# A change to a kernel

A Trainium2 kernel in Tile. Each change is traced through the code before it is run; then its result is given, and at the end why.

## The inputs

From the reference program:

~~~python
D_MODEL = 1024
BATCH = 1
SEQ = 1024
DEPTH = 1
GRID_W = 64
CTX_LEN = 256
MIX_WIDTH = D_MODEL
POOL_WIDTH = MIX_WIDTH // 2
N_POOL_GROUPS = 4
POOL_GROUP_DIM = POOL_WIDTH // N_POOL_GROUPS
POOL_WINDOWS = (2, 4, 8, 16)
ATTN_WIDTH = MIX_WIDTH - POOL_WIDTH
N_HEADS = 8
HEAD_DIM = ATTN_WIDTH // N_HEADS
NA_KH = 8
NA_KW = 16
NA_QB = 16
NA_KB = 32
NA_NCB = GRID_W // NA_QB
D_FF = 4 * D_MODEL
N_MOD = 6
EPS = 1e-6
kernel_name = 'hybrid_pool_natten_dit_block'
_drawn_inputs = setup_inputs
def setup_inputs(seed: int = 0) -> dict:
    key = jax.random.key(seed)
    ks = jax.random.split(key, 17)
    D = D_MODEL
    nrm = jax.random.normal
    return {
        'x': nrm(ks[0], (BATCH, SEQ, D), jnp.float32),
        'c': nrm(ks[1], (BATCH, D), jnp.float32),
        'ctx': nrm(ks[2], (BATCH, CTX_LEN, D), jnp.float32),
        'c_ctx': nrm(ks[3], (D,), jnp.float32),
        'w_mod': nrm(ks[4], (DEPTH, D, N_MOD * D), jnp.float32) * (0.5 * D ** -0.5),
        'b_mod': nrm(ks[5], (DEPTH, N_MOD * D), jnp.float32) * 0.02,
        'g_pre_mix': 1.0 + 0.1 * nrm(ks[6], (DEPTH, D), jnp.float32),
        'g_post_mix': 1.0 + 0.1 * nrm(ks[7], (DEPTH, D), jnp.float32),
        'g_pre_mlp': 1.0 + 0.1 * nrm(ks[8], (DEPTH, D), jnp.float32),
        'g_post_mlp': 1.0 + 0.1 * nrm(ks[9], (DEPTH, D), jnp.float32),
        'w_in': nrm(ks[10], (DEPTH, D, POOL_WIDTH + 3 * ATTN_WIDTH), jnp.float32) * D ** -0.5,
        'pool_w': nrm(ks[11], (DEPTH, N_POOL_GROUPS, POOL_GROUP_DIM, POOL_GROUP_DIM), jnp.float32) * POOL_GROUP_DIM ** -0.5,
        'pool_scale': 1.0 + 0.1 * nrm(ks[12], (DEPTH, POOL_WIDTH), jnp.float32),
        'rpb': 0.1 * nrm(ks[13], (DEPTH, N_HEADS, 2 * NA_KH - 1, 2 * NA_KW - 1), jnp.float32),
        'w_out': nrm(ks[14], (DEPTH, MIX_WIDTH, D), jnp.float32) * MIX_WIDTH ** -0.5,
        'w_mlp_in': nrm(ks[15], (DEPTH, D, D_FF), jnp.float32) * D ** -0.5,
        'w_mlp_out': nrm(ks[16], (DEPTH, D_FF, D), jnp.float32) * D_FF ** -0.5,
    }
def setup_inputs(seed=0):
    import zlib
    import numpy as np
    out = dict(_drawn_inputs(seed))
    spreads = {}
    factors = {'rpb': 8.0}
    for name, (base, spread) in spreads.items():
        noise = np.random.default_rng([zlib.crc32(name.encode()), seed]).standard_normal(out[name].shape)
        drawn = base * np.exp(spread * noise) if base else spread * noise
        out[name] = __import__('jax').numpy.asarray(drawn.astype(out[name].dtype))
    for name, factor in factors.items():
        out[name] = (out[name] * factor).astype(out[name].dtype)
    return out
~~~

## The kernel

This version passes the check below. Parts that the changes do not touch are left out, as marked.

~~~python
from contextlib import ExitStack, contextmanager
import numpy as np
import concourse.bass as bass
import concourse.tile as tile
from concourse import mybir
from concourse.masks import make_identity
from concourse._compat import with_exitstack
F32 = mybir.dt.float32
F32R = mybir.dt.float32r
AF = mybir.ActivationFunctionType
ALU = mybir.AluOpType
PSUM = bass.MemoryType.PSUM
DRAM = bass.MemoryType.DRAM
P = 128
D = 1024
KT = D // P
SEQ = 1024
NT = SEQ // P
CTX = 256
GW = 64
NH = 8
HD = 64
KH, KW = 8, 16
ROWS = SEQ // GW
DFF = 4096
EPS = 1e-6
WINDOWS = (2, 4, 8, 16)
BIG = 3.0e38
QR, QC = 16, 8
NM = GW // QC
NLOC = 3 * P
NKEY = NLOC + CTX
TR, TC = 31, 31
ULEN = QR * TC - 7
def _mask_table():
    m = np.zeros((P, 2, 3, QR, QC), np.float32)
    kr, kc = np.arange(QR)[:, None], np.arange(QC)[None, :]
    for q in range(P):
        r, c = QR - 1 - q // QC, QC - 1 - q % QC
        rs = min(max(r - KH // 2, 0), ROWS - KH)
        for i in range(3):
            rel = QC * (i - 1) + kc - c
            row = (kr >= rs) & (kr < rs + KH) & (kc >= 0)
            m[q, 0, i] = np.where(row, 0.0, BIG)
            m[q, 1, i] = np.where(row & (rel >= -(KW // 2)) & (rel < KW // 2), 0.0, BIG)
    return m.reshape(P, 2 * NLOC)
def _edge_table():
    e = np.zeros((len(WINDOWS), 16), np.float32)
    for g, w in enumerate(WINDOWS):
        lo, hi = w // 2, w - 1 - w // 2
        for i in range(lo):
            e[g, i] = 1.0 / (i + hi + 1)
        for i in range(hi):
            t = SEQ - hi + i
            e[g, 8 + i] = 1.0 / (SEQ - (t - lo))
    return e.reshape(1, -1)
def _pick_table():
    e = np.zeros((P, 4), np.float32)
    for w in range(2):
        for v in range(2):
            e[32 * w + v, 2 * w + v] = e[64 + 32 * w + v, 2 * w + v] = 1.0
    return e
@with_exitstack
def hybrid_block(ctx, tc, x, ctx_in, w_mod, b_mod, gp1, gp2, w_in, pool_w, rpb, w_out, w1, w2, vectors,
                 mask, edge, out):
    nc = tc.nc
    sub, mul, add = ALU.subtract, ALU.mult, ALU.add
    const = ctx.enter_context(tc.tile_pool(name="const", bufs=1))
    wraw = ctx.enter_context(tc.tile_pool(name="wraw", bufs=4))
    whl = ctx.enter_context(tc.tile_pool(name="whl", bufs=8))
    act = ctx.enter_context(tc.tile_pool(name="act", bufs=33))
    small = ctx.enter_context(tc.tile_pool(name="small", bufs=1))
    dram = ctx.enter_context(tc.tile_pool(name="dram", bufs=1, space=DRAM))
    def cst(name, shape, dt=F32):
        return const.tile(shape, dt, tag=name, name=name)
    def sm(name, n, bufs=1):
        return small.tile([P, n], F32, tag=name.split("_")[0], name=name, bufs=bufs)
    def page(name, dt=F32):
        return act.tile([P, 1024], dt, tag="pg", name=name)
    @contextmanager
    def in_order(*engines):
        block = nc.cur_bb
        n = len(block.bb.instructions)
        last = {}
        yield last
        assert nc.cur_bb is block
        for i in block.bb.instructions[n:]:
            if i.engine in engines:
                if i.engine in last:
                    tc.add_manual_dep(i, last[i.engine].name,
                                      mybir.DependencyInfo(mybir.DependencyClass.NoSync, mybir.DependencyReason.DATA),
                                      reason="order")
                last[i.engine] = i
    tiles = lambda a: a.rearrange("(r m c) d -> m r c d", r=QR, m=NM)
    xg, og = tiles(x), tiles(out)
# ... lines 96 to 100 left out
    nc.vector.memset(nhalf, -0.5)
    def mean_square(junk, src, ms):
        nc.scalar.activation(junk, src, AF.Square, scale=D ** -0.5, accum_out=ms)
    def rsqrt_of(name, ms, more=None):
        v = sm(f"v{name}", 1, 4)
        if more is None:
            nc.vector.tensor_scalar_add(v, ms, EPS)
        else:
            nc.vector.scalar_tensor_tensor(v, ms, EPS, more, add, add)
        r = sm(f"r{name}", 1, 4)
        nc.gpsimd.tensor_tensor(r, v, nhalf, ALU.pow)
        return r
    def split(src, hi, lo):
        nc.scalar.copy(hi, src)
        nc.vector.tensor_tensor(lo, src, hi.bitcast(F32), sub)
    def load(name, src):
        raw = wraw.tile([P, 1024], F32, tag="raw", name=f"{name}w")
        nc.sync.dma_start(raw.rearrange("p (a b) -> p a b", b=src.shape[-1]), src)
        return raw
    def high_low(name, raw):
        hi = whl.tile([P, 1024], F32R, tag="hl", name=f"{name}h")
        lo = whl.tile([P, 1024], F32R, tag="hl", name=f"{name}l")
        split(raw, hi, lo)
        return hi, lo
    def weights(name, src):
        return high_low(name, load(name, src))
    def pair(w, kk, c0, n):
        return w[2 * kk * P : (2 * kk + 2) * P, c0 : c0 + n].rearrange("(a p) f -> p a f", p=P)
    def wk(w, k, lo, c, n):
        return w[k // 2][lo][:, (k % 2) * 512 + c : (k % 2) * 512 + c + n]
    def three(ps, ahi, alo, bhi, blo, first, last, more=False):
        nc.tensor.matmul(ps, ahi, bhi, start=first, stop=False, skip_group_check=more)
        nc.tensor.matmul(ps, ahi, blo, start=False, stop=False, skip_group_check=more)
        nc.tensor.matmul(ps, alo, bhi, start=False, stop=last, skip_group_check=more)
    def modulated(tmp, name, src, scale, shift, hi, lo, n, on_act=False):
        h = tmp.tile([P, 512], F32, tag="t", name=f"{name}t")
        if on_act:
            nc.scalar.activation(h[:, :n], src, AF.Identity, bias=shift, scale=scale)
            nc.scalar.copy(hi, h[:, :n])
        else:
            nc.scalar.activation(hi, src, AF.Identity, bias=shift, scale=scale)
            nc.vector.tensor_scalar(h[:, :n], src, scale, shift, mul, add)
        nc.vector.tensor_tensor(lo, h[:, :n], hi.bitcast(F32), sub)
    def mod_sum(name, c, alloc, sT):
        acc = alloc(f"acc{name}")
        nc.gpsimd.memset(acc, 0.0)
        nc.gpsimd.dma_start(acc[0:1, :], b_mod[c * D : (c + 1) * D].rearrange("(o d) -> o d", o=1))
        yield acc
        for k in range(KT):
            w = load(f"wm{name}_{k}", w_mod[k * P : (k + 1) * P, c * D : (c + 1) * D])
            nc.vector.scalar_tensor_tensor(acc, w, sT[:, k : k + 1], acc, mul, add)
            yield acc
    def mod_gate(name, acc, gp, bank):
        g = load(f"gp{name}", gp.rearrange("(o d) -> o d", o=1).to_broadcast([P, D]).rearrange("p (a b) -> p a b", a=2))
        for h in range(2):
            hs = slice(h * 512, (h + 1) * 512)
            ps = bank(f"pg{name}{h}")
            nc.tensor.matmul(ps, ones, acc[:, hs], start=True, stop=True)
            nc.vector.tensor_tensor(acc[:, hs], ps, g[:, hs], mul)
    def mod_column(name, acc, bank):
        ps = bank(f"pc{name}")
        for k in range(KT):
            nc.tensor.matmul(ps[:, k : k + 1], acc[:, k * P : (k + 1) * P], ones[:, 0:1], start=True, stop=True)
        return ps[:, :KT]
    sx = cst("sx", [P, KT])
    a2, s2 = cst("a2", [P, KT]), cst("s2", [P, KT])
    with tc.tile_pool(name="ps1", bufs=8, space=PSUM) as ps1, tc.tile_pool(name="tmp1", bufs=3) as tmp:
        def bank(name):
            return ps1.tile([P, 512], F32, tag="mm", name=name)
        def once(name, shape):
            return tmp.tile(shape, F32, tag=name, name=name, bufs=1)
        ET = mybir.EngineType
        startup = ExitStack()
        last = startup.enter_context(in_order(ET.PE, ET.Activation, ET.DVE, ET.SP))
# ... lines 175 to 177 left out
        g1c, g2c, pscol, pck = cols[:, 32:40], cols[:, 40:48], cols[:, 48:52], cols[:, 52:56]
        def token_tile(name, src):
            t = page(name)
            nc.sync.dma_start(t, src)
            return t
        def mod_load(q, kh, w):
            src = w_mod[:, w * D + q * 256 : w * D + (q + 1) * 256].rearrange("(h k p) f -> h p k f", p=P, h=2)
            t = page(f"wm{q}_{kh}_{w}")
            nc.sync.dma_start(t.rearrange("p (k f) -> p k f", k=4), src[kh])
            return t
# ... lines 188 to 204 left out
        def normalise(name, pages):
            jk = page(f"jk{name}")
            rs = []
            for i, t in enumerate(pages + [None]):
                if t is not None:
                    ms = sm(f"ms{name}_{i}", 1, 4)
                    mean_square(jk, t, ms)
                    rs.append(rsqrt_of(f"t{name}_{i}", ms))
                if i:
                    nc.vector.tensor_scalar_mul(pages[i - 1], pages[i - 1], rs[i - 1])
        def turned(name, pages, k):
            pt = bank(name)
            for i, t in enumerate(pages):
                nc.tensor.transpose(pt[:, i * P : (i + 1) * P], t[:, k * P : (k + 1) * P], ident)
            return pt
# ... lines 220 to 231 left out
        s1 = [cst(f"s1{v}", [P, KT]) for v in range(2)]
        def mod_rows(q):
            pm = bank(f"pm{q}")[:, :256]
            for k in range(KT):
                for w in range(2):
                    c = 2 * (k % 2) + w
                    o = (k % 4) * 256
                    nc.tensor.matmul(pm[32 * c : 32 * c + 32, :], sT[:, k, :], wm[q][k // 4][w][:, o : o + 256],
                                     start=(k < 2), stop=(k >= KT - 2))
            mr = tmp.tile([P, 256], F32, tag="mrow", name=f"mrow{q}", bufs=2)
            nc.scalar.copy(mr, pm)
            return mr
        def shift_scale(q, mr):
            pt = bank(f"pmt{q}")
            for j in range(2):
                nc.tensor.matmul(pt[:, 4 * j : 4 * j + 4], mr[:, j * P : (j + 1) * P], pck, start=True, stop=True)
            pv = pt[:, :8].rearrange("p (j w v) -> p w v j", w=2, v=2)
            hs = slice(2 * q, 2 * q + 2)
            for v in range(2):
                nc.vector.tensor_tensor(a1[v][:, hs], pv[:, 1, v], b_sc[:, hs], add)
                nc.vector.tensor_tensor(a1[v][:, hs], a1[v][:, hs], g1c[:, hs], mul)
                nc.vector.tensor_tensor(s1[v][:, hs], pv[:, 0, v], b_sh[:, hs], add)
        hx = [[None] * KT for _ in range(2)]
        def latent(b, k, src):
            h = page(f"hx{b}_{k}", F32R)
            modulated(tmp, f"hx{b}_{k}", src, a1[0][:, k : k + 1], s1[0][:, k : k + 1], h[:, :512], h[:, 512:], 512,
                      on_act=(b == 1))
            hx[b][k] = h
        def feature_group(ps, w, c, b, ks):
            for k in ks:
                h = hx[b][k]
                three(ps, wk(w, k, 0, c, P), wk(w, k, 1, c, P), h[:, :512], h[:, 512:], k == 0, k == KT - 1)
# ... lines 264 to 266 left out
        def quarter(q):
            wgt.append(high_low(f"wk{q}", raw_k[q]))
            return mod_rows(q)
# ... lines 270 to 302 left out
        def background(n=1):
            for _ in range(n):
                while rest:
                    try:
                        next(rest[0])
                        break
                    except StopIteration:
                        rest.pop(0)
        def mod_features(name, c, use):
            for acc in mod_sum(name, c, page, sx):
                yield
            use(mod_column(name, acc, bank))
        rest.append(mod_features("sh", 3, lambda p: nc.vector.tensor_copy(s2, p)))
        rest.append(mod_features("sc", 4, lambda p: nc.vector.scalar_tensor_tensor(a2, p, 1.0, g2c, add, mul)))
        def in_group(name, c0):
            return [weights(f"{name}{kk}", pair(w_in, kk, c0, 512)) for kk in range(KT // 2)]
        def token_group(ps, w, hk):
            for k in range(KT):
                hi, lo = hk(k)
                three(ps, hi, lo, wk(w, k, 0, 0, 512), wk(w, k, 1, 0, 512), k == 0, k == KT - 1)
# ... lines 323 to 344 left out
        for i in range(2):
# ... lines 346 to 350 left out
            for j in range(4):
                nc.tensor.transpose(pt[:, j * P : (j + 1) * P], kct[:, i, j * P : (j + 1) * P], ident)
            nc.scalar.copy(kcp.rearrange("p (j i t) -> p i j t", j=4, i=2)[:, i],
                               pt.rearrange("p (j t) -> p j t", j=4))
        kc = kcp.rearrange("p (j t) -> p j t", j=4)
        vp = [page(f"v{i}") for i in range(4)]
        for m in range(NM):
            ps = bank(f"pv{m}")
            token_group(ps, wgt, lat_tok(m // 4, m % 4))
            nc.scalar.copy(vp[m // 2][:, (m % 2) * 512 : (m % 2) * 512 + 512], ps)
            background()
        vb = [vp[m // 2][:, (m % 2) * 512 : (m % 2) * 512 + 512] for m in range(NM)]
        wgt = in_group("wu", 0)
        pwt = once("pwt", [P, 4, P])
        nc.sync.dma_start(pwt, pool_w.rearrange("g c d -> c g d"))
        edg = once("edg", [P, 4, 16])
        nc.sync.dma_start(edg, edge.rearrange("o (g e) -> o g e", g=4).to_broadcast([P, 4, 16]))
        yT, dT = [], []
        def pooled(g):
            up, w = yT[g], WINDOWS[g]
            lo, hi = w // 2, w - 1 - w // 2
            bufs = [page(f"sa{g}"), page(f"sb{g}")]
            cur, span, i = up, 1, 0
            while span < w:
                nxt = bufs[i % 2]
                i += 1
                n = SEQ - 2 * span + 1
                nc.vector.tensor_tensor(nxt[:, :n], cur[:, :n], cur[:, span : span + n], add)
                cur, span = nxt, 2 * span
            ed = tmp.tile([P, 16], F32, tag="ed", name=f"ed{g}", bufs=2)
            nc.vector.reduce_sum(ed[:, 0:1], up[:, 0 : hi + 1], axis=mybir.AxisListType.X)
            for q in range(1, lo):
                nc.vector.tensor_tensor(ed[:, q : q + 1], ed[:, q - 1 : q], up[:, hi + q : hi + q + 1], add)
            if hi:
                nc.vector.reduce_sum(ed[:, 7 + hi : 8 + hi], up[:, SEQ - 1 - lo : SEQ], axis=mybir.AxisListType.X)
            for q in range(hi - 2, -1, -1):
                t = SEQ - hi + q
                nc.vector.tensor_tensor(ed[:, 8 + q : 9 + q], ed[:, 9 + q : 10 + q], up[:, t - lo : t - lo + 1], add)
            dp = bufs[i % 2]
            nc.vector.scalar_tensor_tensor(dp[:, lo : SEQ - hi], cur[:, : SEQ - w + 1], 1.0 / w,
                                           up[:, lo : SEQ - hi], mul, sub)
            nc.vector.tensor_tensor(ed[:, :lo], ed[:, :lo], edg[:, g, :lo], mul)
            nc.vector.tensor_tensor(dp[:, :lo], ed[:, :lo], up[:, :lo], sub)
            if hi:
                nc.vector.tensor_tensor(ed[:, 8 : 8 + hi], ed[:, 8 : 8 + hi], edg[:, g, 8 : 8 + hi], mul)
                nc.vector.tensor_tensor(dp[:, SEQ - hi :], ed[:, 8 : 8 + hi], up[:, SEQ - hi :], sub)
            return dp
        def pool_out(g, dp):
            dv = dp.rearrange("p (r m c) -> p m r c", r=QR, m=NM)
            for b in range(2):
                ps = bank(f"py{g}_{b}")
                nc.tensor.matmul(ps, pwt[:, g, :], dv[:, 4 * b : 4 * b + 4], start=True, stop=True)
                nc.scalar.activation(yT[g][:, b * 512 : (b + 1) * 512], ps, AF.Identity, scale=pscol[:, g : g + 1])
        for g in range(4):
            up = page(f"u{g}")
            for b in range(2):
                ps = bank(f"pu{g}_{b}")
                feature_group(ps, wgt, g * P, b, range(KT))
                nc.scalar.copy(up.rearrange("p (r m c) -> p m r c", r=QR, m=NM)[:, 4 * b : 4 * b + 4],
                                   ps.rearrange("p (m r c) -> p m r c", m=4, r=QR))
                background()
            yT.append(up)
            dT.append(pooled(g))
            if g:
                pool_out(g - 1, dT[g - 1])
        background(99)
        wgt = in_group("wq", 512)
        qT = [[None] * 2 for _ in range(4)]
        for b in range(2):
            for j in range(4):
                ps = bank(f"pq{j}_{b}")
                feature_group(ps, wgt, j * P, b, range(KT))
                if b == 0 and j == 0:
                    pool_out(3, dT[3])
                if j % 2 == 0:
                    qp = page(f"q{b}_{j}")
                qT[j][b] = qp[:, (j % 2) * 512 : (j % 2) * 512 + 512]
                nc.scalar.activation(qT[j][b].rearrange("p (m t) -> p m t", t=P)[:, :, ::-1],
                                     ps.rearrange("p (m t) -> p m t", t=P), AF.Identity, scale=-(HD ** -0.5))
    mix = [[None] * 8 for _ in range(2)]
    with (
        tc.tile_pool(name="ps_s", bufs=2, space=PSUM) as ps_s,
        tc.tile_pool(name="ps_t", bufs=2, space=PSUM) as ps_t,
        tc.tile_pool(name="ps_o", bufs=2, space=PSUM) as ps_o,
        tc.tile_pool(name="att", bufs=1) as att,
    ):
        mskp = page("msk")[:, : 2 * NLOC]
        nc.sync.dma_start(mskp, mask)
        msk = mskp.rearrange("p (a i r c) -> p a i r c", a=2, i=3, r=QR)
        tabs = [[page(f"tab{i}{e}") for e in range(2)] for i in range(2)]
# ... lines 441 to 443 left out
        def tables(j):
            u = page(f"U{j}").rearrange("p (e t) -> p e t", e=2)
            for e in range(2):
                base = rpb.offset + (2 * j + e) * TR * TC
                nc.sync.dma_start(u[:, e, :ULEN], bass.AP(tensor=rpb.tensor, offset=base,
                                                                 ap=[[TC, QR], [1, QC], [1, ULEN]]))
            for e in range(2):
                uv = u[:, e, : QR * TC].rearrange("p (r c) -> p r c", c=TC)
                t = tabs[j % 2][e]
                for a, o in ((1, 0), (0, NKEY)):
                    for i in range(3):
                        nc.gpsimd.tensor_tensor(
                            t[:, o + i * P : o + (i + 1) * P].rearrange("p (r c) -> p r c", c=QC),
                            msk[:, a, i], uv[:, :, i * QC : (i + 1) * QC], sub)
        units = [(j, m) for j in range(4) for m in range(NM)]
        probs, least, sums, turns, outs = {}, {}, {}, {}, {}
        def scores(i):
            j, m = units[i]
            inner = 0 < m < NM - 1
            n = NKEY if inner else 4 * P
            o = 1 if m == 0 else 0
            q = qT[j][m // 4]
            cols = slice((m % 4) * P, (m % 4 + 1) * P)
            heads = [slice(e * HD, (e + 1) * HD) for e in range(2)]
            S = [ps_s.tile([P, 1024], F32, tag="S", name=f"S{j}_{m}_{e}") for e in range(2)]
            if inner:
                parts = ((128, kT[j][:, (m - 1) * P : (m + 2) * P]), (512, kc[:, j, :]))
            else:
                parts = ((0, kc[:, j, :]), (256, kT[j][:, (m + o - 1) * P : (m + o + 1) * P]))
            for c0, keys in parts:
                for e, hs in enumerate(heads):
                    nc.tensor.matmul(S[e][:, c0 : c0 + keys.shape[1]], q[hs, cols], keys[hs], start=True, stop=True)
            halves = lambda a: a.rearrange("p (a b) -> p a b", a=2)
            for e in range(2):
                t = tabs[j % 2][e]
                sp = att.tile([P, NKEY], F32, tag="sp", name=f"sp{j}_{m}_{e}", bufs=6)[:, :n]
                if inner:
                    s, bt, to = S[e][:, 128:768], t[:, :NKEY], sp
                else:
                    s, to = halves(S[e][:, 0:512]), halves(sp)
                    if o:
                        bt = halves(t[:, 2 * P : 8 * P])[:, :, P:]
                    else:
                        bt = halves(t[:, NLOC : NLOC + 512])
                nm = sm(f"nm_{i}_{e}", 1, 6)
                nc.vector.tensor_tensor_reduce(out=to, in0=s, in1=bt, scale=1.0, scalar=BIG, op0=add, op1=ALU.min,
                                               accum_out=nm)
                probs[i, e] = sp
                least[i, e] = nm
        def exps(i, e):
            su = sm(f"su_{i}_{e}", 1, 6)
            sp = probs[i, e]
            nc.scalar.activation(sp, sp, AF.Exp, bias=least[i, e], scale=-1.0, accum_out=su)
            sums[i, e] = su
        def shares(i):
            for e in range(2):
                ri = sm(f"ri_{i}_{e}", 1, 6)
                nc.vector.reciprocal(ri, sums[i, e])
                nc.vector.tensor_scalar_mul(probs[i, e], probs[i, e], ri)
        def turn(i, e):
            j, m = units[i]
            if e < 2:
                if e == 0:
                    turns[i] = [page(f"pt{i}").rearrange("p (e i t) -> p e i t", e=2, i=4), None]
                t = ps_t.tile([P, 512], F32, tag="T", name=f"T{i}_{e}")
                for c in range(4):
                    nc.tensor.transpose(t[:, c * P : (c + 1) * P], probs[i, e][:, c * P : (c + 1) * P], ident)
                nc.scalar.copy(turns[i][0][:, e], t.rearrange("p (i t) -> p i t", i=4))
            elif 0 < m < NM - 1:
                t = ps_t.tile([P, 512], F32, tag="T", name=f"T{i}_x")
                for e in range(2):
                    nc.tensor.transpose(t[:, e * P : (e + 1) * P], probs[i, e][:, 4 * P : 5 * P], ident)
                px = page(f"px{i}")[:, : 2 * P].rearrange("p (e t) -> p e t", e=2)
                nc.vector.tensor_copy(px, t[:, : 2 * P].rearrange("p (e t) -> p e t", e=2))
                turns[i][1] = px
        def values(i):
            j, m = units[i]
            b = m // 4
            if m % 4 == 0:
                outs[j, b] = ps_o.tile([P, 512], F32, tag="po", name=f"po{j}_{b}")
            po = outs[j, b]
            vc = [vcp[:, 0:512], vcp[:, 512:1024]]
            if 0 < m < NM - 1:
                vs = vb[m - 1 : m + 2] + vc
            else:
                o = 1 if m == 0 else 0
                vs = vc + vb[m + o - 1 : m + o + 1]
            pt, px = turns[i]
            for c, v in enumerate(vs):
                for e in range(2):
                    f = (2 * j + e) * HD
                    nc.tensor.matmul(po[e * HD : (e + 1) * HD, (m % 4) * P : (m % 4 + 1) * P], v[:, f : f + HD],
                                     pt[:, e, c] if c < 4 else px[:, e], start=(c == 0), stop=(c == len(vs) - 1))
            if m % 4 == 3:
                mp = page(f"mix{b}_{4 + j}", F32R)
                hi, lo = (mp[:, o : o + 512].rearrange("p (m t) -> p m t", t=P) for o in (0, 512))
                pv = po.rearrange("p (m t) -> p m t", t=P)[:, :, ::-1]
                nc.scalar.copy(hi, pv)
                nc.vector.tensor_tensor(lo, pv, hi.bitcast(F32), sub)
                mix[b][4 + j] = mp
        N = len(units)
        tables(0)
        gate1 = mod_sum("ga", 2, page, sx)
        with in_order(ET.PE, ET.Activation, ET.DVE):
            for i in range(N + 3):
                if i < N and units[i][1] == 2 and units[i][0] < 3:
                    tables(units[i][0] + 1)
                if i % 3 == 0:
                    G1 = next(gate1, None) or G1
                if i < N:
                    scores(i)
                for e in range(2):
                    if 1 < i <= N + 1:
                        turn(i - 2, e)
                    if i < N:
                        exps(i, e)
                if 0 < i <= N:
                    shares(i - 1)
                if i > 2:
                    values(i - 3)
                if 1 < i <= N + 1:
                    turn(i - 2, 2)
    with tc.tile_pool(name="ps2", bufs=8, space=PSUM) as ps2, tc.tile_pool(name="tmp2", bufs=4) as tmp:
        def bank(name):
            return ps2.tile([P, 512], F32, tag="mm", name=name)
        for g in range(4):
            for b in range(2):
                mp = page(f"mix{b}_{g}", F32R)
                split(yT[g][:, b * 512 : (b + 1) * 512], mp[:, :512], mp[:, 512:])
                mix[b][g] = mp
        mod_gate("a", G1, gp1, bank)
        order = (4, 5, 6, 0, 1, 2, 3, 7)
        ssm = [sm(f"ssm{h}", NT) for h in range(2)]
        mp1 = [page(f"mp1_{t}") for t in range(NT)]
        def out_group(h):
            wo = {kk: weights(f"wo{h}_{kk}", pair(w_out, kk, h * 512, 512)) for kk in (2, 3, 0, 1)}
            hs = slice(h * 512, (h + 1) * 512)
            for t in range(NT):
                b, i = t // 4, t % 4
                ps = bank(f"pw{h}_{t}")
                for n, k in enumerate(order):
                    mp = mix[b][k]
                    three(ps, mp[:, i * P : (i + 1) * P], mp[:, 512 + i * P : 512 + (i + 1) * P],
                          wk(wo, k, 0, 0, 512), wk(wo, k, 1, 0, 512), n == 0, n == 7)
                jk = tmp.tile([P, 512], F32, tag="t", name=f"jo{h}_{t}")
                mean_square(jk, ps, ssm[h][:, t : t + 1])
                nc.vector.tensor_tensor(mp1[t][:, hs], ps, G1[:, hs], mul)
                yield t
        for _ in out_group(0):
            pass
        x1d = [dram.tile([P, D], F32, tag=f"x1_{t}", name=f"x1_{t}") for t in range(NT)]
        tok = {}
        plain = {}
        def normal_pair(b, kp):
            f = page(f"nf{b}_{kp}")
            for o in range(2):
                k = 2 * kp + o
                pt = bank(f"px{b}_{k}")
                for i in range(4):
                    nc.tensor.transpose(pt[:, i * P : (i + 1) * P], mp1[4 * b + i][:, k * P : (k + 1) * P], ident)
                fo = f[:, o * 512 : (o + 1) * 512]
                if b and o:
                    nc.vector.tensor_scalar(fo, pt, a2[:, k : k + 1], s2[:, k : k + 1], mul, add)
                else:
                    nc.scalar.activation(fo, pt, AF.Identity, bias=s2[:, k : k + 1], scale=a2[:, k : k + 1])
            return f
        def token_part(name, kp, f):
            hi, lo = page(f"th{name}_{kp}", F32R), page(f"tl{name}_{kp}", F32R)
            split(f, hi, lo)
            tok[name, kp] = hi, lo
        def first_half():
            for kp in (0, 1, 2, 3):
                plain[0, kp] = normal_pair(0, kp)
                token_part("B11" if kp < 2 else "B21", kp % 2, plain[0, kp])
        def second_half():
            for kp in range(2):
                b11, b21 = plain[0, kp], plain[0, kp + 2]
                b12, b22 = normal_pair(1, kp), normal_pair(1, kp + 2)
                t1, t2 = page(f"t1_{kp}"), page(f"t2_{kp}")
                nc.vector.tensor_tensor(t1, b12, b11, sub)
                nc.vector.tensor_tensor(t2, b22, t1, sub)
                token_part("T2", kp, t2)
                token_part("T1", kp, t1)
                nc.vector.tensor_tensor(b12, b22, b12, sub)
                token_part("T3", kp, b12)
                token_part("B22", kp, b22)
                nc.vector.tensor_tensor(b21, b21, t2, sub)
                token_part("T4", kp, b21)
        for t in out_group(1):
            rs = rsqrt_of(f"m_{t}", ssm[0][:, t : t + 1], ssm[1][:, t : t + 1])
            xt = page(f"xr{t}")
            nc.sync.dma_start(xt, xg[t])
            nc.vector.scalar_tensor_tensor(xt, mp1[t], rs, xt, mul, add)
            nc.gpsimd.dma_start(x1d[t], xt)
            ms = sm(f"sx_{t}", 1, 2)
            mean_square(mp1[t], xt, ms)
            nc.vector.tensor_scalar_mul(mp1[t], xt, rsqrt_of(f"n_{t}", ms))
            if t == 4:
                first_half()
        NF = DFF // P
        NPAIR = NF // 2
        EARLY = 5
        hidd = [[dram.tile([P, 512], F32, tag=f"hd{b}_{f}", name=f"hd{b}_{f}") for f in range(NF)] for b in range(2)]
        def weight_parts(p, which):
            raw = []
            for kh in range(2):
                r = load(f"wa{p}_{kh}_{which[0]}", w1[kh * 512 : (kh + 1) * 512, p * 256 : (p + 1) * 256]
                         .rearrange("(a p) f -> p a f", p=P))
                raw.append(r.rearrange("p (a f) -> p a f", a=4))
            a = {(i, kh): raw[kh][:, :, i * P : (i + 1) * P] for i in range(2) for kh in range(2)}
            blocks = lambda v: v.rearrange("p (a f) -> p a f", a=4)
            made = {}
            def combined(n, x, y, op):
                made[n] = blocks(tmp.tile([P, 512], F32, tag="t", name=f"{n}_{p}"))
                nc.vector.tensor_tensor(made[n], x, y, op)
            for n in which:
                if n == "S2":
                    combined("S1", a[1, 0], a[1, 1], add)
                    combined("S2", made["S1"], a[0, 0], sub)
                elif n == "S3":
                    combined("S3", a[0, 0], a[1, 0], sub)
                elif n == "S4":
                    combined("S4", a[0, 1], made["S2"], sub)
                src = {"A11": a[0, 0], "A12": a[0, 1], "A22": a[1, 1]}.get(n)
                if src is None:
                    src = made[n]
                w = whl.tile([P, 1024], F32R, tag="hl", name=f"wp{n}_{p}")
                split(src, blocks(w[:, :512]), blocks(w[:, 512:]))
                yield w
        def product(ps, w, name, begin):
            for k in range(4):
                hi, lo = (t[:, (k % 2) * 512 : (k % 2) * 512 + 512] for t in tok[name, k // 2])
                three(ps, w[:, k * P : (k + 1) * P], w[:, 512 + k * P : 512 + (k + 1) * P], hi, lo,
                      begin and k == 0, k == 3, more=not begin)
        def part(name):
            return tmp.tile([P, 512], F32, tag="z", name=name, bufs=7)
        def squared(p, i, b, src):
            r = part(f"r{p}_{i}_{b}")
            nc.scalar.activation(r, src, AF.Relu)
            nc.scalar.activation(r, r, AF.Square)
            nc.scalar.dma_start(hidd[b][2 * p + i], r)
        early = {}
        def pair_first(p):
            x = bank(f"phx{p}")
            product(x, next(parts), "B11", True)
            s1 = part(f"s1_{p}")
            nc.scalar.copy(s1, x)
            return x, s1
        def pair_second(p, x):
            product(x, next(parts), "B21", False)
            squared(p, 0, 0, x)
        def lookahead(gens, n):
            ahead = []
            for g in gens:
                for w in g:
                    ahead.append(w)
                    if len(ahead) > n:
                        yield ahead.pop(0)
            yield from ahead
        def sequence():
            for p in range(0, EARLY, 2):
                both = [weight_parts(q, ("A11", "A12")) for q in (p, p + 1) if q < EARLY]
                for _ in range(2):
                    for g in both:
                        yield next(g)
            for p in range(NPAIR):
                yield from weight_parts(p, ("S2", "S1", "S3", "S4", "A22") if p < EARLY else
                                        ("A11", "S2", "S1", "S3", "A12", "S4", "A22"))
        parts = lookahead([sequence()], 4)
        gate2 = mod_sum("gb", 5, page, sx)
        with in_order(ET.PE):
            for p in range(0, EARLY, 2):
                both = [q for q in (p, p + 1) if q < EARLY]
                for q in both:
                    early[q] = pair_first(q)
                for q in both:
                    pair_second(q, early[q][0])
                if p == 0:
                    second_half()
            for p in range(NPAIR):
                x, s1 = early.get(p) or pair_first(p)
                y = bank(f"phy{p}")
                product(y, next(parts), "T2", True)
                u2 = part(f"u2_{p}")
                nc.vector.tensor_tensor(u2, y, s1, add)
                z = bank(f"phz{p}")
                product(z, next(parts), "T1", True)
                s5 = part(f"s5_{p}")
                nc.scalar.copy(s5, z)
                v = bank(f"phv{p}")
                product(v, next(parts), "T3", True)
                c22 = part(f"c22_{p}")
                nc.vector.tensor_tensor(c22, v, u2, add)
                nc.vector.tensor_tensor(c22, c22, s5, add)
                squared(p, 1, 1, c22)
                if p >= EARLY:
                    pair_second(p, x)
                product(z, next(parts), "B22", False)
                c12 = part(f"c12_{p}")
                nc.vector.tensor_tensor(c12, z, u2, add)
                squared(p, 0, 1, c12)
                product(v, next(parts), "T4", False)
                c21 = part(f"c21_{p}")
                nc.vector.tensor_tensor(c21, v, u2, add)
                squared(p, 1, 0, c21)
                if p:
                    G2 = next(gate2, None) or G2
                else:
                    G2 = next(gate2)
        mod_gate("b", G2, gp2, bank)
        FC = 4
        NC = NF // FC
        def split_pages(name, raw):
            hi, lo = page(f"{name}h", F32R), page(f"{name}l", F32R)
            split(raw, hi, lo)
            return hi, lo
        for b in range(2):
            ps = [[bank(f"py{b}_{t}_{h}") for h in range(2)] for t in range(4)]
            for c in range(NC):
                hid = []
                for ff in range(2):
                    r = wraw.tile([P, 1024], F32, tag="raw", name=f"hr{b}_{c}_{ff}")
                    for o in range(2):
                        nc.sync.dma_start(r[:, o * 512 : (o + 1) * 512], hidd[b][c * FC + 2 * ff + o])
                    hid.append(split_pages(f"hid{b}_{c}_{ff}", r))
                wv = [[split_pages(f"wb{b}_{c}_{h}_{ff}", load(f"wb{b}_{c}_{h}_{ff}", pair(w2, c * 2 + ff, h * 512, 512)))
                       for ff in range(2)] for h in range(2)]
                for t in range(4):
                    for h in range(2):
                        for f in range(FC):
                            hh, hl = (v[:, (f % 2) * 512 + t * P : (f % 2) * 512 + (t + 1) * P] for v in hid[f // 2])
                            three(ps[t][h], hh, hl, wk(wv[h], f, 0, 0, 512), wk(wv[h], f, 1, 0, 512),
                                  c == 0 and f == 0, c == NC - 1 and f == FC - 1)
                    if c < NC - 1:
                        continue
                    m = 4 * b + t
                    xt = page(f"xo{m}")
                    nc.sync.dma_start(xt, x1d[m])
                    z = page(f"z{m}")
                    sq = []
                    for h in range(2):
                        y = ps[t][h]
                        sq.append(sm(f"sy{h}_{m}", 1, 2))
                        jk = tmp.tile([P, 512], F32, tag="t", name=f"jy{h}_{m}")
                        mean_square(jk, y, sq[h])
                        nc.vector.tensor_tensor(z[:, h * 512 : (h + 1) * 512], y, G2[:, h * 512 : (h + 1) * 512], mul)
                    rs = rsqrt_of(f"y_{m}", sq[0], sq[1])
                    for h in range(2):
                        hs = slice(h * 512, (h + 1) * 512)
                        nc.vector.scalar_tensor_tensor(xt[:, hs], z[:, hs], rs, xt[:, hs], mul, add)
                        nc.sync.dma_start(og[m][:, :, hs], xt[:, hs])
_OUT = ((1, SEQ, D), "float32")
def kernel(x, c, ctx, c_ctx, w_mod, b_mod, g_pre_mix, g_post_mix, g_pre_mlp, g_post_mlp,
           w_in, pool_w, pool_scale, rpb, w_out, w_mlp_in, w_mlp_out):
    import concourse.bacc as bacc
    from concourse.bass_utils import run_bass_kernel_spmd
    arr = lambda a: np.ascontiguousarray(np.asarray(a))
    rp = np.zeros((NH, TR, TC), np.float32)
    rp[:, KH : KH + 2 * KH - 1, :] = np.asarray(rpb)[0]
    cols = [np.asarray(v).reshape(-1, P).T for v in
            (c, c_ctx, np.asarray(b_mod)[0, : 2 * D], g_pre_mix, g_pre_mlp, pool_scale)]
    ins = {
        "x": arr(x)[0], "ctx": arr(ctx)[0], "w_mod": arr(w_mod)[0], "b_mod": arr(b_mod)[0],
        "gp1": arr(g_post_mix)[0], "gp2": arr(g_post_mlp)[0], "w_in": arr(w_in)[0], "pool_w": arr(pool_w)[0],
        "rpb": rp, "w_out": arr(w_out)[0], "w1": arr(w_mlp_in)[0], "w2": arr(w_mlp_out)[0],
        "vectors": arr(np.concatenate(cols + [_pick_table()], axis=1)), "mask": _mask_table(), "edge": _edge_table(),
    }
    nc = bacc.Bacc("TRN2", target_bir_lowering=False, num_devices=1)
    args = [nc.dram_tensor(f"in_{n}", a.shape, mybir.dt.from_np(a.dtype), kind="ExternalInput").ap()
            for n, a in ins.items()]
    args.append(nc.dram_tensor("out_0", (SEQ, D), F32, kind="ExternalOutput").ap())
    with tile.TileContext(nc) as tc:
        hybrid_block(tc, *args)
    r = run_bass_kernel_spmd(nc, [{f"in_{n}": a for n, a in ins.items()}], core_ids=[0])
    return r.results[0]["out_0"].reshape(1, SEQ, D)
~~~

## The check

Each version is built for the chip and then run in the instruction-level simulator with its race detector on. The run must end, and the outputs must be finite and agree with the reference within bounds. A version can fail by a data race, a semaphore race, a deadlock, NaN or inf, wrong values, a read of memory that it has not written, or a refusal by the build. The simulator fills memory that was never written with NaN and refuses most reads of bytes that still belong to an earlier tile. Tile gives a tile its slot at its first write; tiles of one tag take their slots in the order in which the code first writes them, while other ready work may be reordered; a deadlock over slots is found when the kernel is built.

## Change 1, to the kernel above

~~~diff
--- before.py
+++ after.py
@@ -563,9 +563,10 @@
                     values(i - 3)
                 if 1 < i <= N + 1:
                     turn(i - 2, 2)
-    with tc.tile_pool(name="ps2", bufs=8, space=PSUM) as ps2, tc.tile_pool(name="tmp2", bufs=4) as tmp:
-        def bank(name):
-            return ps2.tile([P, 512], F32, tag="mm", name=name)
+    with tc.tile_pool(name="ps2", bufs=8, space=PSUM) as ps2:
+      def bank(name):
+          return ps2.tile([P, 512], F32, tag="mm", name=name)
+      with tc.tile_pool(name="tmp2", bufs=4) as tmp:
         for g in range(4):
             for b in range(2):
                 mp = page(f"mix{b}_{g}", F32R)
@@ -643,7 +644,8 @@
         NF = DFF // P
         NPAIR = NF // 2
         EARLY = 5
-        hidd = [[dram.tile([P, 512], F32, tag=f"hd{b}_{f}", name=f"hd{b}_{f}") for f in range(NF)] for b in range(2)]
+        hidd = {n: [dram.tile([P, 1024], F32, tag=f"hd{n}_{g}", name=f"hd{n}_{g}") for g in range(NPAIR // 2)]
+                for n in ("A11", "A12", "A22", "S1", "S2", "S3", "S4")}
         def weight_parts(p, which):
             raw = []
             for kh in range(2):
@@ -681,7 +683,9 @@
             r = part(f"r{p}_{i}_{b}")
             nc.scalar.activation(r, src, AF.Relu)
             nc.scalar.activation(r, r, AF.Square)
-            nc.scalar.dma_start(hidd[b][2 * p + i], r)
+            return r
+        def keep(name, p, src):
+            nc.scalar.dma_start(hidd[name][p // 2][:, (p % 2) * 512 : (p % 2) * 512 + 512], src)
         early = {}
         def pair_first(p):
             x = bank(f"phx{p}")
@@ -691,7 +695,9 @@
             return x, s1
         def pair_second(p, x):
             product(x, next(parts), "B21", False)
-            squared(p, 0, 0, x)
+            r = squared(p, 0, 0, x)
+            keep("A11", p, r)
+            return r
         def lookahead(gens, n):
             ahead = []
             for g in gens:
@@ -710,7 +716,6 @@
                 yield from weight_parts(p, ("S2", "S1", "S3", "S4", "A22") if p < EARLY else
                                         ("A11", "S2", "S1", "S3", "A12", "S4", "A22"))
         parts = lookahead([sequence()], 4)
-        gate2 = mod_sum("gb", 5, page, sx)
         with in_order(ET.PE):
             for p in range(0, EARLY, 2):
                 both = [q for q in (p, p + 1) if q < EARLY]
@@ -735,63 +740,140 @@
                 c22 = part(f"c22_{p}")
                 nc.vector.tensor_tensor(c22, v, u2, add)
                 nc.vector.tensor_tensor(c22, c22, s5, add)
-                squared(p, 1, 1, c22)
+                r22 = squared(p, 1, 1, c22)
+                keep("A22", p, r22)
+                sa, sb = page(f"sa{p}"), page(f"sb{p}")
                 if p >= EARLY:
-                    pair_second(p, x)
+                    r11 = pair_second(p, x)
+                else:
+                    r11 = sb[:, 512:]
+                    nc.sync.dma_start(r11, hidd["A11"][p // 2][:, (p % 2) * 512 : (p % 2) * 512 + 512])
                 product(z, next(parts), "B22", False)
                 c12 = part(f"c12_{p}")
                 nc.vector.tensor_tensor(c12, z, u2, add)
-                squared(p, 0, 1, c12)
+                r21 = squared(p, 0, 1, c12)
+                nc.vector.tensor_tensor(sa[:, :512], r21, r22, add)
+                keep("S1", p, sa[:, :512])
+                nc.vector.tensor_tensor(sa[:, 512:], sa[:, :512], r11, sub)
+                keep("S2", p, sa[:, 512:])
+                nc.vector.tensor_tensor(sb[:, :512], r11, r21, sub)
+                keep("S3", p, sb[:, :512])
                 product(v, next(parts), "T4", False)
                 c21 = part(f"c21_{p}")
                 nc.vector.tensor_tensor(c21, v, u2, add)
-                squared(p, 1, 0, c21)
-                if p:
-                    G2 = next(gate2, None) or G2
-                else:
-                    G2 = next(gate2)
-        mod_gate("b", G2, gp2, bank)
-        FC = 4
-        NC = NF // FC
-        def split_pages(name, raw):
-            hi, lo = page(f"{name}h", F32R), page(f"{name}l", F32R)
-            split(raw, hi, lo)
+                r12 = squared(p, 1, 0, c21)
+                keep("A12", p, r12)
+                nc.vector.tensor_tensor(sb[:, 512:], r12, sa[:, 512:], sub)
+                keep("S4", p, sb[:, 512:])
+      with tc.tile_pool(name="tmp3", bufs=4) as tmp:
+        NG = NPAIR // 2
+        w2v = w2.rearrange("(k i p) n -> i p k n", i=2, p=P)
+        def columns(raw, i, h, g):
+            nc.sync.dma_start(raw.rearrange("p (a f) -> p a f", a=2), w2v[i][:, 2 * g : 2 * g + 2, h * 512 : (h + 1) * 512])
+            return raw
+        def wcols(name, i, h, g):
+            return columns(wraw.tile([P, 1024], F32, tag="raw", name=f"{name}_{g}"), i, h, g)
+        def hidden(name, g):
+            r = tmp.tile([P, 1024], F32, tag="h", name=f"hr{name}_{g}", bufs=4)
+            nc.sync.dma_start(r, hidd[name][g])
+            hi, lo = page(f"hh{name}_{g}", F32R), page(f"hl{name}_{g}", F32R)
+            split(r, hi, lo)
             return hi, lo
-        for b in range(2):
-            ps = [[bank(f"py{b}_{t}_{h}") for h in range(2)] for t in range(4)]
-            for c in range(NC):
-                hid = []
-                for ff in range(2):
-                    r = wraw.tile([P, 1024], F32, tag="raw", name=f"hr{b}_{c}_{ff}")
-                    for o in range(2):
-                        nc.sync.dma_start(r[:, o * 512 : (o + 1) * 512], hidd[b][c * FC + 2 * ff + o])
-                    hid.append(split_pages(f"hid{b}_{c}_{ff}", r))
-                wv = [[split_pages(f"wb{b}_{c}_{h}_{ff}", load(f"wb{b}_{c}_{h}_{ff}", pair(w2, c * 2 + ff, h * 512, 512)))
-                       for ff in range(2)] for h in range(2)]
-                for t in range(4):
-                    for h in range(2):
-                        for f in range(FC):
-                            hh, hl = (v[:, (f % 2) * 512 + t * P : (f % 2) * 512 + (t + 1) * P] for v in hid[f // 2])
-                            three(ps[t][h], hh, hl, wk(wv[h], f, 0, 0, 512), wk(wv[h], f, 1, 0, 512),
-                                  c == 0 and f == 0, c == NC - 1 and f == FC - 1)
-                    if c < NC - 1:
-                        continue
-                    m = 4 * b + t
-                    xt = page(f"xo{m}")
-                    nc.sync.dma_start(xt, x1d[m])
-                    z = page(f"z{m}")
-                    sq = []
-                    for h in range(2):
-                        y = ps[t][h]
-                        sq.append(sm(f"sy{h}_{m}", 1, 2))
-                        jk = tmp.tile([P, 512], F32, tag="t", name=f"jy{h}_{m}")
-                        mean_square(jk, y, sq[h])
-                        nc.vector.tensor_tensor(z[:, h * 512 : (h + 1) * 512], y, G2[:, h * 512 : (h + 1) * 512], mul)
-                    rs = rsqrt_of(f"y_{m}", sq[0], sq[1])
-                    for h in range(2):
-                        hs = slice(h * 512, (h + 1) * 512)
-                        nc.vector.scalar_tensor_tensor(xt[:, hs], z[:, hs], rs, xt[:, hs], mul, add)
-                        nc.sync.dma_start(og[m][:, :, hs], xt[:, hs])
+        def four(name):
+            return [bank(f"{name}_{t}") for t in range(4)]
+        def halves(name):
+            both = [page(f"{name}{i}") for i in range(2)]
+            return [both[t // 2][:, (t % 2) * 512 : (t % 2) * 512 + 512] for t in range(4)]
+        def token_sums(ps, t, groups, first, last, more):
+            n = 2 * len(groups)
+            for j in range(n):
+                a, w = groups[j // 2]
+                o = (j % 2) * 512
+                three(ps[t], a[0][:, o + t * P : o + (t + 1) * P], a[1][:, o + t * P : o + (t + 1) * P],
+                      w[0][:, o : o + 512], w[1][:, o : o + 512], first and j == 0, last and j == n - 1, more=more)
+        def block_product(ps, groups, first, last, more=False):
+            for t in range(4):
+                token_sums(ps, t, groups, first, last, more)
+        t1, t2 = [], []
+        ends = lambda g: (g == 0, g == NG - 1)
+        gate2 = mod_sum("gb", 5, page, sx)
+        with in_order(ET.PE):
+            x = four("pyx")
+            for g in range(NG):
+                t1.append(columns(page(f"b11_{g}"), 0, 0, g))
+                a, w = hidden("A11", g), high_low(f"b11_{g}", t1[g])
+                block_product(x, [(a, w)], *ends(g))
+                G2 = next(gate2)
+            for G2 in gate2:
+                pass
+            s1 = halves("s1")
+            for t in range(4):
+                nc.scalar.copy(s1[t], x[t])
+            y = four("pyy")
+            for g in range(NG):
+                b12, b22 = wcols("b12", 0, 1, g), wcols("b22", 1, 1, g)
+                nc.vector.tensor_tensor(t1[g], b12, t1[g], sub)
+                t2.append(page(f"t2_{g}"))
+                nc.vector.tensor_tensor(t2[g], b22, t1[g], sub)
+                a, w = hidden("S2", g), high_low(f"t2_{g}", t2[g])
+                block_product(y, [(a, w)], *ends(g))
+                a, w = hidden("A12", g), high_low(f"b21_{g}", wcols("b21", 1, 0, g))
+                block_product(x, [(a, w)], False, g == NG - 1, more=True)
+            u2 = halves("u2")
+            for t in range(4):
+                nc.vector.tensor_tensor(u2[t], y[t], s1[t], add)
+            mod_gate("b", G2, gp2, bank)
+            sq = [sm(f"sy{h}", NT) for h in range(2)]
+            def gated(m, h, src, dst):
+                jk = tmp.tile([P, 512], F32, tag="t", name=f"jy{h}_{m}", bufs=3)
+                mean_square(jk, src, sq[h][:, m : m + 1])
+                nc.vector.tensor_tensor(dst, src, G2[:, h * 512 : (h + 1) * 512], mul)
+            c11 = halves("c11")
+            for t in range(4):
+                gated(t, 0, x[t], c11[t])
+            v, z = four("pyv"), four("pyz")
+            for g in range(NG):
+                b12, b22 = wcols("b12", 0, 1, g), wcols("b22", 1, 1, g)
+                nc.vector.tensor_tensor(b12, b22, b12, sub)
+                a, w = hidden("S3", g), high_low(f"t3_{g}", b12)
+                block_product(v, [(a, w)], *ends(g))
+                a, w = hidden("S1", g), high_low(f"t1_{g}", t1[g])
+                block_product(z, [(a, w)], *ends(g))
+            c22, s5 = halves("c22"), halves("s5")
+            for t in range(4):
+                nc.vector.tensor_tensor(c22[t], v[t], u2[t], add)
+                nc.scalar.copy(s5[t], z[t])
+            for t in range(4):
+                nc.vector.tensor_tensor(c22[t], c22[t], s5[t], add)
+                gated(4 + t, 1, c22[t], c22[t])
+            def finish(m, h, src, other):
+                xt = page(f"xo{m}")
+                nc.sync.dma_start(xt, x1d[m])
+                c = tmp.tile([P, 512], F32, tag="t", name=f"c{m}", bufs=3)
+                nc.vector.tensor_tensor(c, src, u2[m % 4], add)
+                gated(m, h, c, c)
+                rs = rsqrt_of(f"y_{m}", sq[0][:, m : m + 1], sq[1][:, m : m + 1])
+                for hh, y in ((1 - h, other), (h, c)):
+                    hs = slice(hh * 512, (hh + 1) * 512)
+                    nc.vector.scalar_tensor_tensor(xt[:, hs], y, rs, xt[:, hs], mul, add)
+                    nc.sync.dma_start(og[m][:, :, hs], xt[:, hs])
+            FINAL = 2
+            gv, gz = [], []
+            for g in range(NG):
+                b22, b21 = wcols("b22", 1, 1, g), wcols("b21", 1, 0, g)
+                nc.vector.tensor_tensor(b21, b21, t2[g], sub)
+                gv.append((hidden("A22", g), high_low(f"t4_{g}", b21)))
+                if g < NG - FINAL:
+                    block_product(v, gv[g:], False, False, more=True)
+                gz.append((hidden("S4", g), high_low(f"b22_{g}", b22)))
+                if g < NG - FINAL:
+                    block_product(z, gz[g:], False, False, more=True)
+            for t in range(4):
+                token_sums(v, t, gv[-FINAL:], False, True, True)
+                finish(4 + t, 0, v[t], c22[t])
+            for t in range(4):
+                token_sums(z, t, gz[-FINAL:], False, True, True)
+                finish(t, 1, z[t], c11[t])
 _OUT = ((1, SEQ, D), "float32")
 def kernel(x, c, ctx, c_ctx, w_mod, b_mod, g_pre_mix, g_post_mix, g_pre_mlp, g_post_mlp,
            w_in, pool_w, pool_scale, rpb, w_out, w_mlp_in, w_mlp_out):
~~~

### Trace

1. Hunks in order.
 - Pools: `ps2` becomes the outer pool and `tmp2` an inner one that now ends after the first MLP product.
 - `hidd`: becomes seven names, each with 8 DRAM tiles [128, 1024].
 - `squared`: no longer stores; it returns `r` (tag `z`). `keep` does the store on the ACT queue.
 - `pair_second`: keeps `A11` and returns `r`.
 - `gate2`: moved later.
 - Main loop: two new pages `sa`, `sb`, the sums S1 to S4, and a read-back of A11 for early pairs.
 - Second MLP product: rewritten as a seven-product scheme in `tmp3` (`h` 4 slots, `t` 3 slots), with banks x, y, v, z of four each and long-lived pages.

2. Are the stored names the right blocks? `squared(p, i, b, ...)` has feature parity i and token half b. r11 is (0,0), r22 is (1,1), r21 is `squared(p, 0, 1, c12)` and r12 is `squared(p, 1, 0, c21)`. The code forms S1 = A21+A22, S2 = S1-A11, S3 = A11-A21 and S4 = A12-S2, a consistent Winograd set.

3. Does the second half combine them correctly?
 - T1 = B12-B11, T2 = B22-T1, T3 = B22-B12, and `b21 - t2` is the negated T4.
 - x = A11·B11 is copied to s1, then gains A12·B21, giving C11. u2 = S2·T2 + s1.
 - c22 = S3·T3 + u2 + S1·T1. v gains A22·(B21-T2), so v + u2 = C21. z gains S4·B22, so z + u2 = C12.
 - `finish(4 + t, 0, v[t], c22[t])` and `finish(t, 1, z[t], c11[t])` put each at its own place. The algebra holds.

4. Do the contraction indices agree? `w2.rearrange("(k i p) n -> i p k n", i=2, p=P)` gives row 256k+128i+p, and `columns` takes k = 2g, 2g+1. `keep` puts pair p in tile p//2, half p%2. For g = 0 these are pairs 0 and 1, for g = 3 pairs 6 and 7, for g = 7 pairs 14 and 15. `token_sums` uses the same `o` on both sides, so they match.

5. PSUM: x and y fill 8 banks. `mod_gate("b", ...)` takes two after the u2 adds have released y. v and z take eight once x and the gate banks are read. Reopening x, v and z uses start=False. The PSUM page of the Trainium skill says a matmul without `first_mm` adds where the bit is set, and that VectorE and ScalarE accesses do not change the bits. Each bank keeps one tile between its groups, so no other start clears it.

6. Does `tmp3` fit? `tmp2` holds 4·2 KiB + 7·2 KiB = 22 KiB; `tmp3` holds 4·4 KiB + 3·2 KiB = 22 KiB. The sum of concurrent pools does not grow.

7. Pages during the first product: seven `tok` names times 2 kp times 2 tiles is 28. Adding `sa` and `sb` gives 30 of 33; the old gate page is no longer there. This tag has room.

8. Tag `z`: `part` still says `bufs=7`, while r22, r11 and r21 now live longer. Does the count still fit? The early part first. `EARLY = 5`, so `pair_first` writes s1_0 to s1_4. Each s1_q is read only by `nc.vector.tensor_tensor(u2, y, s1, add)` in trip q. The early r tiles leave after their `keep` stores. Entering trip p = 0, five slots are held: s1_0 to s1_4.

9. Trip p = 0, in order of first writes.
 - u2_0: 6 held; its add releases s1_0, leaving 5.
 - s5_0: 6 held.
 - c22_0: 7 held (s1_1 to s1_4, u2, s5, c22). The second c22 add releases s5, leaving 6.
 - r22 (`r0_1_1`): 7 held; its Relu releases c22, leaving 6: s1_1 to s1_4, u2_0, r22.
 - r11 is `sb[:, 512:]`, a page, and takes nothing here.
 - c12_0: 7 held: s1_1, s1_2, s1_3, s1_4, u2_0, r22, c12_0.
 - r21 (`r0_0_1`): its first write is `nc.scalar.activation(r, src, AF.Relu)` with src = c12_0. An eighth slot is needed.

10. Can any of the seven leave before that Relu?
 - c12_0 is read by that Relu itself.
 - r22 is read by `nc.vector.tensor_tensor(sa[:, :512], r21, r22, add)`, which needs r21 written.
 - u2_0 is still read by the c21 add, `nc.vector.tensor_tensor(c21, v, u2, add)`. That add first writes c21_0, a `z` tile after r21 in order.
 - s1_1 to s1_4 are released by u2_1 to u2_4, themselves `z` tiles first written later than r21.
 So all seven wait on r21 and r21 waits on one of them.

11. Is the count trustworthy against the old code? There r22 had only the store as its last reader. At the old Relu of c12 the live set was s1_1 to s1_4, u2, c12 and the new r: exactly 7. The old peak met `bufs=7` with nothing spare. The new S1 add extends r22 over r21's first write and makes it 8.

12. Could reordering help? Moving u2_1 ahead would break the first-write order of the tag. No schedule escapes.

13. Later trips, briefly. At p = 5 no s1 is stored ahead. At r21 the live set is u2, r22, r11, c12, r21, which is 5 and fits. The trouble is confined to early trips; p = 0 meets it first, and p = 1 with three stored s1 tiles would need only 7.

14. Remaining page count in the last phase: t1 8, t2 8, s1 2, u2 2, the gate 1, and hidden pairs of 2 pages each. In the y loop that is 21 plus about 4 for two hidden pairs, under 33. In the final stage t2 8, u2, c11 and c22 6, G2 1, and four kept hidden pairs 8 also fit. The kept weight pairs there are 4·2 = 8 `hl` tiles, exactly the `whl` slots. That is tight but closed: all are written before the final sums.

15. Weighing: algebra, indices, PSUM reopening and space close. The cycle over tag `z` at p = 0 holds on every schedule and shows while slots are allotted, before any value is computed. The forecast is a deadlock found by the build, at the first write of `r0_0_1`.

Verdict before the run: it deadlocks (chance of passing: 4 in 100).

### Result

The version deadlocked.

~~~text
DeadlockException: Deadlock detected!
Tile r0_0_1_4711 (needed by I-4712, InstActivation from kernel.py::684) is waiting for a slot of tag 'z' of pool 'tmp2' (bufs=7); all of that tag's slots are held by c12_0_4709, r0_1_1_4685, s1_1_4351, s1_2_4515, s1_3_4533, s1_4_4599, u2_0_4638.
Tile wpS1_3_4913 (needed by I-4914, InstTensorCopy from kernel.py::114) is waiting for a slot of tag 'hl' of pool 'whl' (bufs=8); all of that tag's slots are held by wpA22_1_4746, wpA22_2_4869, wpS1_2_4790, wpS2_2_4772, wpS2_3_4895, wpS3_2_4817, wpS4_1_4722, wpS4_2_4845.
Tile wa5_1_A11w_5135 (needed by I-5136, InstDMACopy from kernel.py::118) is waiting for a slot of tag 'raw' of pool 'wraw' (bufs=4); all of that tag's slots are held by wa3_1_S2w_4889, wa4_0_S2w_5010, wa4_1_S2w_5012, wa5_0_A11w_5133.
Tile S2_4_5016 (needed by I-5017, InstTensorTensor from kernel.py::660) is waiting for a slot of tag 't' of pool 'tmp2' (bufs=4); all of that tag's slots are held by S1_3_4891, S1_4_5014, S3_3_4938, S4_3_4966.
If the tiles on a line above must be live at the same time, raise bufs= for their tag or give some of them another tag.
  line 897, in kernel: with tile.TileContext(nc) as tc:
~~~

## Trying a fix

Steps 9 and 10 found this: r0_0_1_4711 is r21 of pair 0, the eighth live tile of tag `z`, and c12_0, r0_1_1, s1_1 to s1_4 and u2_0 hold all seven slots. The waits on `hl`, `raw` and `t` are in later weight preparation and follow from it.

~~~diff
--- before.py
+++ after.py
@@ -680,6 +680,7 @@
         def part(name):
             return tmp.tile([P, 512], F32, tag="z", name=name, bufs=7)
-        def squared(p, i, b, src):
-            r = part(f"r{p}_{i}_{b}")
+        def squared(p, i, b, src, r=None):
+            if r is None:
+                r = part(f"r{p}_{i}_{b}")
             nc.scalar.activation(r, src, AF.Relu)
             nc.scalar.activation(r, r, AF.Square)
@@ -752,5 +753,5 @@
                 c12 = part(f"c12_{p}")
                 nc.vector.tensor_tensor(c12, z, u2, add)
-                r21 = squared(p, 0, 1, c12)
+                r21 = squared(p, 0, 1, c12, sb[:, :512])
                 nc.vector.tensor_tensor(sa[:, :512], r21, r22, add)
                 keep("S1", p, sa[:, :512])
~~~

r21 now lives in `sb[:, :512]`, unused until S3 overwrites it in place after S1 has read it. Its Relu needs no `z` slot and frees c12_0; the S1 add frees r22, so tag `z` peaks at seven. No byte of SBUF is added, and pages stay at 30 of 33. The risk is a fault in the rewritten second product, hidden so far by the deadlock, such as numeric bounds; recounting its slots and banks found none. Chance of passing: 85 in 100.

The patched version passed the check.

The run confirms that moving r21 to `sb[:, :512]` removes the cycle and that the waits on `hl`, `raw` and `t` went with it; the patched version was not run on a chip. The patch cures the fault for the check and gives up no product or sum of the change. "the S1 add frees r22" is incomplete: `keep("A22", p, r22)` must also have ended. Tag `z` still reaches seven of seven, with nothing spare.

## Why change 1 failed

The rule is Tile's first-write order: a waiting tile cannot be passed by later tiles of its tag, so when every slot of the tag is one that only the writer or a reader of the waiting tile, or work on a tile after it, can free, none ever comes free. In the first kernel r22's last reader was its store, which did not depend on r21. That protected these lines, although all seven slots were already in use.

On a chip. The build stops while the instructions are being ordered, so no program exists and nothing reaches a chip.

The trace in hindsight. The forecast was right. Steps 8 to 10 decided it: the message's seven holders and the refused tile are the ones they name. Recounted, step 14's 21 pages in the y loop include the two u2 pages, which are first written after that loop, so 19 are held there beside the hidden pairs; its conclusion stands. Step 11's old peak of 7 holds, as does step 13's 7 for p = 1: three s1, u2, r22, c12, r21. The patched version keeps the second-product code, so its pass agrees with steps 2 to 6 and with the space sums of steps 7 and 14 under the check. Step 13's later trips under the failing code were not run, because the build stopped.

To carry over. When a change gives a pooled tile a later reader, recount that tag at each first write before that reader, with tiles stored ahead included, and check whether every reader that would free a slot depends on the waiting tile or on a tile of the tag that is first written after it.
